# A change to a kernel

A Trainium2 kernel in raw Bass. Each change is traced through the code before it is run; then its result is given, and at the end why.

## The inputs

From the reference program:

~~~python
D_MODEL = 1024
BATCH = 1
SEQ = 512
DEPTH = 2
HEAD_DIM = 64
QBLOCK = 128
N_A = 8
N_B = 8
N_B_KV = 2
WINDOW = 128
N_C = 8
N_IDX = 8
D_IDX = 32
TOPK_MAX = 256
N_D = 8
Q_LORA = 256
KV_LORA = 128
QK_NOPE = 64
QK_ROPE = 32
V_DIM = 64
ROPE_THETA = 10000.0
REL_BUCKETS = 32
REL_MAX_EXACT = 16
REL_MAX_DIST = 128
REL_SLOTS = N_B + N_C
D_FF = 4 * D_MODEL
EPS = 1e-6
EVEN_SIZES = (N_A * HEAD_DIM, N_A * HEAD_DIM, N_A * HEAD_DIM, N_A,
              N_B * HEAD_DIM, N_B_KV * HEAD_DIM, N_B_KV * HEAD_DIM)
EVEN_IN = sum(EVEN_SIZES)
EVEN_OUT = N_A * HEAD_DIM + N_B * HEAD_DIM
ODD_SIZES = (N_C * HEAD_DIM, HEAD_DIM, HEAD_DIM,
             N_IDX * D_IDX, D_IDX, N_IDX,
             Q_LORA, KV_LORA, QK_ROPE)
ODD_IN = sum(ODD_SIZES)
ODD_OUT = N_C * HEAD_DIM + N_D * V_DIM
kernel_name = "hybrid_fox_swa_dsa_mla_trunk"
_drawn_inputs = setup_inputs
def setup_inputs(seed: int = 0) -> dict:
    key = jax.random.key(seed)
    ks = jax.random.split(key, 20)
    NE = (DEPTH + 1) // 2
    NO = DEPTH // 2
    f32 = jnp.float32
    def nrm(k, shape, fan_in):
        return jax.random.normal(k, shape, f32) * (fan_in ** -0.5)
    def gain(k, shape):
        return 1.0 + 0.02 * jax.random.normal(k, shape, f32)
    return {
        "x": jax.random.normal(ks[0], (BATCH, SEQ, D_MODEL), f32),
        "norm_mix_e": gain(ks[1], (NE, D_MODEL)),
        "w_in_e": nrm(ks[2], (NE, D_MODEL, EVEN_IN), D_MODEL),
        "b_forget": 2.0 + 0.5 * jax.random.normal(ks[3], (NE, N_A), f32),
        "sink_logits": 0.5 * jax.random.normal(ks[4], (NE, N_B), f32),
        "w_out_e": nrm(ks[5], (NE, EVEN_OUT, D_MODEL), EVEN_OUT),
        "norm_mix_o": gain(ks[6], (NO, D_MODEL)),
        "w_in_o": nrm(ks[7], (NO, D_MODEL, ODD_IN), D_MODEL),
        "norm_cq": gain(ks[8], (NO, Q_LORA)),
        "norm_ckv": gain(ks[9], (NO, KV_LORA)),
        "w_uq": nrm(ks[10], (NO, Q_LORA, N_D * (QK_NOPE + QK_ROPE)), Q_LORA),
        "w_ukv": nrm(ks[11], (NO, KV_LORA, N_D * (QK_NOPE + V_DIM)), KV_LORA),
        "w_out_o": nrm(ks[12], (NO, ODD_OUT, D_MODEL), ODD_OUT),
        "norm_mlp": gain(ks[13], (DEPTH, D_MODEL)),
        "w_mlp1": nrm(ks[14], (DEPTH, D_MODEL, D_FF), D_MODEL),
        "w_mlp2": nrm(ks[15], (DEPTH, D_FF, D_MODEL), D_FF),
        "rel_bias": 0.5 * jax.random.normal(ks[16], (REL_BUCKETS, REL_SLOTS), f32),
        "norm_final": gain(ks[17], (D_MODEL,)),
    }
def setup_inputs(seed=0):
    import zlib
    import numpy as np
    out = dict(_drawn_inputs(seed))
    spreads = {}
    factors = {'norm_mix_e': 4.436,
     'sink_logits': 8.0,
     'norm_mix_o': 5.97,
     'norm_cq': 8.0,
     'norm_ckv': 8.0,
     'norm_final': 2.868}
    for name, (base, spread) in spreads.items():
        noise = np.random.default_rng([zlib.crc32(name.encode()), seed]).standard_normal(out[name].shape)
        drawn = base * np.exp(spread * noise) if base else spread * noise
        out[name] = __import__('jax').numpy.asarray(drawn.astype(out[name].dtype))
    for name, factor in factors.items():
        out[name] = (out[name] * factor).astype(out[name].dtype)
    return out
~~~

## The kernel

This version passes the check below. Parts that the changes do not touch are left out, as marked.

~~~python
from contextlib import ExitStack
import numpy as np
import concourse.bass as bass
from concourse import mybir
F32 = mybir.dt.float32
F32R = mybir.dt.float32r
BF16 = mybir.dt.bfloat16
ALU = mybir.AluOpType
ACT = mybir.ActivationFunctionType
AX = mybir.AxisListType
P = 128
D = 1024
KT = D // P
S = 512
NQ = S // P
DFF = 4 * D
GROUPS = DFF // D
EPS = 1e-6
NEG = -1e30
TAKEN = -3e38
HD = 64
NH = 8
W = 128
# ... lines 24 to 30 stand in the diff
BUCKETS, MAX_EXACT, MAX_DIST = 32, 16, 128
EVEN_IN, ODD_IN = 2312, 1352
C_LEN, B_LEN = S + P - 1, 2 * W + P - 1
def shape_constants():
    def bucket(n):
        nf = np.float32(max(n, MAX_EXACT)) / np.float32(MAX_EXACT)
        large = MAX_EXACT + int(np.float32(np.log(nf)) / np.float32(np.log(MAX_DIST / MAX_EXACT))
                                * np.float32(BUCKETS - MAX_EXACT))
        return n if n < MAX_EXACT else min(large, BUCKETS - 1)
    onehot = np.zeros((BUCKETS + 1, 1024), np.float32)
    for i in range(C_LEN):
        dist = S - 1 - i
        onehot[bucket(dist) if dist >= 0 else BUCKETS, i] = 1
    for i in range(B_LEN):
        dist = 2 * W - 1 - i
        onehot[bucket(dist) if 0 <= dist < W else BUCKETS, C_LEN + i] = 1
    ident = np.eye(P, dtype=np.float32)
    hot = np.zeros((P, NH), np.float32)
    for q in range(4):
        hot[32 * q:32 * q + NH] = np.eye(NH)
    pos = np.arange(S, dtype=np.float32)
    inv = (np.float32(10000.0) ** (-np.arange(0, ROPE, 2, dtype=np.float32) / np.float32(ROPE))).astype(np.float32)
    ang = inv[:, None] * pos[None, :]
    cos, sin = np.cos(ang).astype(np.float32), np.sin(ang).astype(np.float32)
    rope = np.zeros((P, S), np.float32)
    rope[0:64] = 1
    rope[64:96] = np.concatenate([cos, cos])
    rope[96:128] = np.concatenate([-sin, sin])
    causal = np.where(np.arange(P)[None, :] <= np.arange(P)[:, None], 0, NEG).astype(np.float32)
    fixed = np.concatenate([ident, hot, ident[::-1], causal], axis=1)
    return {"c_onehot": onehot, "c_fixed": np.ascontiguousarray(fixed), "c_rope": rope}
N_CONST = 14
NORMS = ("mix_e", "mlp0", "mix_o", "cq", "ckv", "mlp1", "final")
NORM_TILES = (KT, KT, KT, 2, 1, KT, KT)
SQ_BEFORE = {k: sum(NORM_TILES[:i]) for i, k in enumerate(NORMS)}
ADD_BEFORE = {k: sum(NORM_TILES[:i]) - i for i, k in enumerate(NORMS)}
XG_BEFORE = {"mix_e": 0, "mlp0": KT, "mix_o": 2 * KT, "mlp1": 3 * KT, "final": 4 * KT}
def slab_plan():
# ... lines 69 to 71 left out
    odd = [("nar", 896), ("qi0", 640), ("qi1", 768), ("cq0", 936), ("cq1", 1064), ("ckv", 1192), ("kv", 512)] \
        + [(f"qc{i}", P * i) for i in range(4)]
    return even, odd
EVEN, ODD = slab_plan()
# ... lines 76 to 78 left out
N_IN1 = N_MLP0 + 2 * KT * GROUPS
N_OUT1 = N_IN1 + len(ODD)
N_MLP1 = N_OUT1 + KT
N_END = N_MLP1 + 2 * KT * GROUPS
NAR = N_IN1
GAIN = {"mix_e": 0, "mlp0": 8, "mix_o": 16, "mlp1": 24, "final": 32, "cq": 40, "ckv": 42}
N_GAIN = 43
def trunk(nc, x, norm_mix_e, w_in_e, b_forget, sink_logits, w_out_e, norm_mix_o, w_in_o, norm_cq, norm_ckv,
          w_uq, w_ukv, w_out_o, norm_mlp, w_mlp1, w_mlp2, rel_bias, norm_final,
          c_onehot, c_fixed, c_rope, out):
    with ExitStack() as ctx:
# ... lines 90 to 102 left out
        rstd_q = sb("rstd_q", [P, S])
# ... lines 104 to 113 left out
        rope = sb("rope", [P, S])
# ... lines 115 to 161 left out
        cq = (tiles(2), tiles(2))
        ckv = (take(S), take(S))
# ... lines 164 to 177 left out
        qc_raw = [rope[:, :], strip_raw[:, 0, :], strip_raw[:, 1, :], rstd[:, :]]
# ... lines 179 to 181 left out
        g_rows = rstd_q[0:N_GAIN, 0:P]
        table = rstd_q[0:BUCKETS + 1, P:P + 2 * NH]
        w_scaled = rstd_q[0:N_IDX, :]
# ... lines 185 to 198 left out
        slab_done = sem("slab_done")
        slab_taken = sem("slab_taken")
# ... lines 201 to 211 left out
        spread_done = sem("spread_done")
        norm_ready = sem("norm_ready")
# ... lines 214 to 277 left out
        def weights_of(n):
# ... lines 279 to 285 left out
            if N_IN1 <= n < N_OUT1:
                return block(w_in_o[0], ODD[n - N_IN1][1])
            return block(w_out_o[0], P * (n - N_OUT1))
# ... lines 289 to 328 left out
        def out_order(first):
            return list(range(KT)) if first == 0 else [4, 5, 6, 7, 0, 1, 2, 3]
        def head_steps(first, last):
            return range(first - (4 if attention(first) == "D" else 3), last)
        def latent(first, j):
            return first == 2 * NH <= j < 3 * NH
# ... lines 335 to 347 left out
        def _(sp):
# ... lines 349 to 396 left out
            for key, src in (("mix_e", norm_mix_e[0]), ("mlp0", norm_mlp[0]), ("mix_o", norm_mix_o[0]),
                             ("mlp1", norm_mlp[1]), ("final", norm_final), ("cq", norm_cq[0]), ("ckv", norm_ckv[0])):
# ... lines 399 to 405 left out
            sp.dma_start(rope[:, :], c_rope).then_inc(consts_loaded, 16)
# ... lines 407 to 425 left out
            for n in range(N_IN1, N_OUT1 + 4):
# ... lines 427 to 430 left out
            for n in range(N_OUT1 + 4, N_MLP1):
# ... lines 432 to 440 left out
        def _(pe):
# ... lines 442 to 459 left out
            def slab_tiles(n, ks, whole):
                pe.wait_ge(w_hi, n + 1)
                pe.wait_ge(w_lo, n + 1)
                for k in ks:
                    cols = slice(P * k, P * (k + 1))
                    last = product(pj(n)[:, :], (wh[:, n % 2, cols], wl[:, n % 2, cols]), (xh[:, k, :], xl[:, k, :]),
                                   start=k == whole[0], stop=k == whole[-1])
                if ks[-1] == whole[-1]:
                    last.then_inc(slab_done, 1)
            def sum_squares(norm):
                if norm == "ckv":
                    pe.wait_ge(norm_ready, NORMS.index(norm))
                    pe.wait_ge(sq_ready, SQ_BEFORE[norm] + 1)
                else:
                    pe.wait_ge(sq_added, ADD_BEFORE[norm] + NORM_TILES[NORMS.index(norm)] - 1)
                for a in range(NQ):
                    last = mm(bank[0][:, a:a + 1], sqsum[:, P * a:P * (a + 1)], ones[:, 0:1], start=True, stop=True)
                last.then_inc(sum_ready, 1)
            def spread(norm):
                pe.wait_ge(diag_ready, NORMS.index(norm) + 1)
                mm(bank[0][:, :], ones[:, :], sq[:, 0, :], start=True, stop=True).then_inc(spread_done, 1)
            def turn_values(n, b):
                pe.wait_ge(slab_taken, n + 1)
# ... lines 483 to 486 left out
            def mlp_group(n0, H0, norm, g):
                base = n0 + 16 * g
                for s in range(2 * KT):
                    n = base + s
                    pe.wait_ge(slab_taken, n - 3)
                    if s < KT:
                        wait = (lambda k: pe.wait_ge(xg_lo, XG_BEFORE[norm] + k + 1)) if s == 0 else None
                        part = {0: lambda: sum_squares(norm), 1: lambda: spread(norm)}.get(s) if isinstance(g, int) else None
# ... lines 495 to 564 left out
            def turn_probs(j):
                slot = j % 2
                if j == 0:
                    pe.wait_ge(slab_taken, N_OUT0)
                if j == 2 * NH:
                    pe.wait_ge(slab_taken, N_OUT1)
# ... lines 571 to 575 left out
                for i, (kt, b, col, q0, nq) in enumerate(parts):
                    if (i == 0 or parts[i - 1][1] != b):
                        before = [x for x in range(j) if x // (2 * NH) == j // (2 * NH) and any(bb == b for bb, _ in pt_banks(x))]
                        if before:
                            x = before[-1]
                            k = [bb for bb, _ in pt_banks(x)].index(b)
# ... lines 582 to 596 left out
            def values(j):
# ... lines 598 to 600 left out
                for i, (kt, b, col, q0, nq) in enumerate(pt_parts(j)):
                    k = [bb for bb, _ in pt_banks(j)].index(b)
# ... lines 603 to 613 left out
            def latent_query(h):
# ... lines 615 to 619 left out
                if h == 2:
                    pe.wait_ge(slab_taken, N_OUT1)
                for k in range(2):
                    last = product(latent_banks(h)[0][:, :],
                                   (wuq[0][:, k, P * h:P * (h + 1)], wuq[1][:, k, P * h:P * (h + 1)]),
                                   (cq[0][:, k, :], cq[1][:, k, :]), start=k == 0, stop=k == 1)
                last.then_inc(dq_ready, 1)
            def latent_key(h):
                if h == 0:
                    pe.wait_ge(norm_ready, NORMS.index("ckv") + 1)
                if h >= 2:
                    pe.wait_ge(dq_taken, 2 * h + 1)
                product(latent_banks(h)[1][0:64, :], (wuk[0][:, HD * h:HD * (h + 1)], wuk[1][:, HD * h:HD * (h + 1)]),
                        ckv).then_inc(dq_ready, 1)
            def heads(first, last, steps):
                for s in steps:
                    if first <= s + 2 < last:
                        scores(s + 2)
                    if latent(first, s + 4):
                        latent_query((s + 4) % NH)
                    if first <= s:
                        values(s)
                    if first <= s + 1 < last:
                        turn_probs(s + 1)
                    if latent(first, s + 4):
                        latent_key((s + 4) % NH)
            def out_projection(n0, first, last):
                order = out_order(first)
                pe.wait_ge(o_lo, last - 2)
                slab_tiles(n0, order[:-1], order)
# ... lines 650 to 652 left out
                if early:
                    slab_tiles(n0 + 1, order[:early], order)
                pe.wait_ge(o_lo, last)
                slab_tiles(n0, order[-1:], order)
                slab_tiles(n0 + 1, order[early:], order)
                for n in range(n0 + 2, n0 + KT):
                    if n >= n0 + 4:
                        pe.wait_ge(slab_taken, n - 3)
                    slab_tiles(n, order, order)
# ... lines 662 to 679 left out
            for n in range(N_OUT0):
# ... lines 681 to 683 left out
                if n >= 4:
                    pe.wait_ge(slab_taken, n - 3)
                if n == N_OUT0 - 1:
                    pe.wait_ge(p_lo, len(EVEN) - 4)
                    heads(0, 2 * NH, steps0[:2])
                width = NH if name == "fa" else P
                dst = pj(n)[0:NH, :] if name == "fa" else pj(n)[:, :]
                part = {0: lambda: sum_squares("mix_e"), 1: lambda: spread("mix_e")}.get(n)
                slab(n, n % 2, dst, (xh, xl), (lambda k: pe.wait_ge(xg_lo, k + 1)) if n == 0 else None, width,
                     part, KT - 1 if n == 0 else 3)
                prev = EVEN[n - 1][0] if n else ""
                if prev in ("va0", "va1", "va2", "va3", "vb"):
                    v = [e[0] for e in EVEN if e[0][0] == "v"].index(prev)
                    if v >= 2:
                        pe.wait_ge(p_lo, n - 2)
                    turn_values(n - 1, 1 + v % 2)
            heads(0, 2 * NH, steps0[2:-1])
            out_projection(N_OUT0, 0, 16)
            mlp(N_MLP0, 0, "mlp0")
            def input_slab(i, norm_part=None, after=KT - 1):
                n = N_IN1 + i
                pe.wait_ge(slab_taken, n - 3)
                slab(n, n % 2, pj(n)[:, :], (xh, xl), (lambda k: pe.wait_ge(xg_lo, 2 * KT + k + 1)) if i == 0 else None,
                     norm_part=norm_part, after=after)
            input_slab(0, lambda: sum_squares("mix_o"), 4)
            input_slab(1, lambda: spread("mix_o"), 3)
            input_slab(2)
            input_slab(3)
            pe.wait_ge(wi_scaled, 1)
            for a in range(NQ):
                last = nc.tensor.transpose(bank[3][:, 8 * a:8 * a + 8], w_scaled[:, P * a:P * (a + 1)],
                                           ident[0:8, 0:8])
            last.then_inc(wi_turned, 1)
            pe.wait_ge(p_lo, len(EVEN) + 3)
            for i in range(N_IDX):
                r = 32 * (i % 4)
                for blk in (1, 2, 3):
                    if i:
                        pe.wait_ge(relu_ready, 3 * (i - 1) + blk)
                    w = SC[blk][1]
# ... lines 724 to 729 stand in the diff
                    pe.wait_ge(low_lo, KT)
                if a >= 2:
# ... lines 732 to 742 stand in the diff
            latent_values(0)
            latent_values(1)
            input_slab(9, lambda: heads(2 * NH, 4 * NH, steps1[:1]), 3)
            latent_values(2)
            latent_values(3)
            input_slab(10, lambda: heads(2 * NH, 4 * NH, steps1[1:2]), 3)
            heads(2 * NH, 4 * NH, steps1[2:-1])
            out_projection(N_OUT1, 16, 32)
            mlp(N_MLP1, KT * GROUPS, "mlp1")
            pe.wait_ge(slab_taken, N_END)
            sum_squares("final")
            pe.wait_ge(xg_hi, XG_BEFORE["final"] + KT)
            for a in range(NQ):
                for half in range(2):
                    i = 2 * a + half
                    if i >= 6:
                        pe.wait_ge((fin_v, fin_a)[half], (i - 6) // 2 + 1)
                    for k in range(4):
                        last = nc.tensor.transpose(bank[1 + i % 6][:, P * k:P * (k + 1)],
                                                   xT[:, 4 * half + k, P * a:P * (a + 1)], ident[:, :])
                    last.then_inc(fin_turned, 1)
        @block.scalar
        def _(act):
            def copy(dst, src, scale=1.0):
                return nc.scalar.activation(dst, src, ACT.Copy, scale=scale)
            def split(slot, loaded, free, width=P):
                act.wait_ge(raw_loaded[slot], loaded)
                if free is not None:
                    act.wait_ge(slab_done, free)
                copy(wh[:, slot, 0:KT * width], raw[:, slot, 0:KT * width]).then_inc(w_hi, 1)
            def split_slab(n):
                if n < N_END:
                    split(n % 2, raw_count(n), n - 1 if n >= 2 else None, NH if n == 0 else P)
            def square(norm, m, src, wait=None):
                if wait is not None:
                    act.wait_ge(*wait)
                if m == 0:
                    if NORMS.index(norm):
                        act.wait_ge(sum_ready, NORMS.index(norm))
# ... lines 782 to 787 left out
            def root(norm):
                act.wait_ge(rec_ready, NORMS.index(norm) + 1)
# ... lines 790 to 792 left out
            def projected(p, name, n):
                t = tbuf[:, n % 2, :]
                if name[0] == "v":
                    v = [e[0] for e in EVEN if e[0][0] == "v"].index(name)
# ... lines 797 to 808 left out
                act.wait_ge(slab_taken, n + 1)
# ... lines 810 to 829 left out
                elif name[0:2] == "cq" or name == "ckv":
                    norm = name[0:2] if name[0:2] == "cq" else name
                    m = int(name[2]) if norm == "cq" else 0
                    square(norm, m, t)
                    g = GAIN[norm] + m
                    copy(cq[0][:, m, :] if norm == "cq" else ckv[0], t, gain[:, g:g + 1]).then_inc(p_hi, 1)
# ... lines 836 to 840 left out
            def forget_gate(p):
# ... lines 842 to 847 left out
                copy(fl[0:NH, :], rstd_q[0:NH, :]).then_inc(p_hi, 1)
# ... lines 849 to 851 left out
            def mlp_group(n0, H0, g, norm=None, low=False):
                for s in range(2 * KT):
# ... lines 854 to 859 left out
                    elif norm:
                        m = s - KT
                        square(norm, m, xT[:, m, :], (slab_taken, n + 1))
# ... lines 863 to 892 left out
            def heads(first, last, steps):
                for s in steps:
                    if first <= s + 3 < last and attention(s + 3) in "BC":
                        strip(s + 3)
                    if latent(first, s + 1):
                        factors_of_sums(s + 1)
                    if first <= s:
# ... lines 900 to 904 left out
                    if latent(first, s + 3):
# ... lines 906 to 908 left out
                    if first == 2 * NH and 0 <= s - first < 4:
                        i = s - first
                        act.wait_ge(slab_taken, N_OUT1 - 3 + i)
                        copy(qc[0][:, i, :], qc_raw[i]).then_inc(qc_hi, 1)
                    if first <= s + 2 < last:
# ... lines 914 to 925 left out
                    if first <= s:
# ... lines 927 to 929 left out
                    if latent(first, s + 4):
# ... lines 931 to 933 left out
            def out_projection(n0, norm):
                for m in range(KT):
                    n = n0 + m
                    act.wait_ge(slab_done, n + 1)
                    split_slab(n + 2)
                    square(norm, m, xT[:, m, :], (slab_taken, n + 1))
# ... lines 940 to 962 left out
            split_slab(0)
            split_slab(1)
            act.wait_ge(x_copied, 2 * NQ)
            act.wait_ge(setup_act, 1)
            for m in range(KT):
                normed_hi("mix_e", m)
                square("mix_e", m, xT[:, m, :])
            root("mix_e")
            steps = head_steps(0, 2 * NH)
            for n in range(N_OUT0):
                if n == N_OUT0 - 1:
                    heads(0, 2 * NH, steps[:2])
                split_slab(n + 2)
                if 0 < n <= len(EVEN) - 4:
                    projected(n - 1, EVEN[n - 1][0], n - 1)
            heads(0, 2 * NH, steps[2:3])
            for n in range(N_OUT0 - 4, N_OUT0):
                projected(n, EVEN[n][0], n)
            heads(0, 2 * NH, steps[3:])
            out_projection(N_OUT0, "mlp0")
            mlp(N_MLP0, 0, "mlp0", "mix_o", low=True)
            p0 = len(EVEN)
            root("mix_o")
            split_slab(N_IN1 + 2)
            split_slab(N_IN1 + 3)
            projected(p0, "nar", N_IN1)
            projected(p0 + 1, "qi0", N_IN1 + 1)
            split_slab(N_IN1 + 4)
            projected(p0 + 2, "qi1", N_IN1 + 2)
            split_slab(N_IN1 + 5)
            projected(p0 + 3, "cq0", N_IN1 + 3)
            for i in range(N_IDX):
                for blk in (1, 2, 3):
                    c0, w = SC[blk]
                    act.wait_ge(idx_ready, 3 * i + blk)
                    if i:
                        act.wait_ge(idx_added, 3 * (i - 1) + blk)
                    else:
# ... lines 1001 to 1006 stand in the diff
            last.then_inc(kr_hi, 1)
            def latent_values_hi(a):
                act.wait_ge(diag_ready, NORMS.index("ckv") + 1)
# ... lines 1010 to 1019 stand in the diff
                if i == 8:
                    root("ckv")
                    projected(p0 + 6, "kv", N_IN1 + 6)
                if i == 9:
                    latent_values_hi(0)
                    latent_values_hi(1)
                    heads(2 * NH, 4 * NH, steps[:1])
                if i == 10:
                    latent_values_hi(2)
                    latent_values_hi(3)
                    heads(2 * NH, 4 * NH, steps[1:2])
                split_slab(n + 2)
            heads(2 * NH, 4 * NH, steps[2:])
            out_projection(N_OUT1, "mlp1")
            mlp(N_MLP1, KT * GROUPS, "mlp1", "final")
            root("final")
            act.wait_ge(fin_ready, 1)
            for a in range(NQ):
                act.wait_ge(fin_turned, 2 * a + 2)
                if a >= 2:
                    act.wait_ge(out_stored[a % 2], 16)
                copy(otok[:, a % 2, 512:1024], bank[1 + (2 * a + 1) % 6][:, :], fin[:, 3, a:a + 1]).then_inc(fin_a, 1)
        @block.gpsimd
        def _(pool):
            def sub(dst, a, b):
                return nc.gpsimd.tensor_tensor(dst, a, b, ALU.subtract)
            def split(slot, n, width=P):
                pool.wait_ge(w_hi, n + 1)
                c = slice(0, KT * width)
                sub(wl[:, slot, c], raw[:, slot, c], wh[:, slot, c].bitcast(F32)).then_inc(w_lo, 1)
            def mlp(n0, groups):
                with pool.Fori(0, groups) as g:
                    for s in range(2 * KT):
                        split((n0 + s) % 2, 16 * g + (n0 + s))
            def low(m):
                src, dst = low_pieces()[m]
                pool.wait_ge(low_hi, m + 1)
# ... lines 1057 to 1074 left out
                    sub(strip_l[:, slot, 0:width], strip_raw[:, slot, 0:width],
                        strip_h[:, slot, 0:width].bitcast(F32)).then_inc(prep_ready, 1)
            def heads(first, last, steps):
                for s in steps:
                    if first == 2 * NH and 0 <= s - first < 4:
                        i = s - first
                        pool.wait_ge(qc_hi, i + 1)
                        sub(qc[1][:, i, :], qc_raw[i], qc[0][:, i, :].bitcast(F32)).then_inc(qc_lo, 1)
                    if first <= s + 3 < last and s + 3 >= 2:
                        prepare(s + 3)
                    if latent(first, s + 3):
                        split_key(s + 3)
                    if latent(first, s + 4):
                        rotate_query(s + 4)
                        split_query(s + 4)
            def rotate_query(j):
                h = j % NH
                if h:
                    pool.wait_ge(dq_lo, 2 * h)
                else:
                    pool.wait_ge(w_lo, N_OUT1)
                pool.wait_ge(dq_taken, 2 * h + 1)
                nc.gpsimd.tensor_tensor(tbuf[64:96, 0, :], tbuf[64:96, 0, :], sq[64:96, 0, :], ALU.add).then_inc(dq_t, 1)
            def split_query(j):
                h, slot = j % NH, j % 2
                pool.wait_ge(dq_hi, 2 * h + 1)
                pool.wait_ge(dq_t, h + 1)
                sub(qd[1][0:96, slot, :], tbuf[0:96, 0, :], qd[0][0:96, slot, :].bitcast(F32)).then_inc(dq_lo, 1)
            def split_key(j):
                h, slot = j % NH, j % 2
                pool.wait_ge(dq_hi, 2 * h + 2)
                sub(kd[1][0:HD, slot, :], tbuf[0:HD, 1, :], kd[0][0:HD, slot, :].bitcast(F32)).then_inc(dq_lo, 1)
            for n in range(N_OUT0 + 2):
                if n in (N_OUT0 - 4, N_OUT0 - 3):
                    prepare(n - (N_OUT0 - 4))
                split(n % 2, n, NH if n == 0 else P)
            heads(0, 2 * NH, head_steps(0, 2 * NH))
# ... lines 1112 to 1118 stand in the diff
                    low(m)
            pool.wait_ge(idx_added, 3 * N_IDX)
            for blk in (1, 2, 3):
                c0 = SC[blk][0] + P * blk
                last = nc.gpsimd.affine_select(out=score[:, c0:c0 + P], in_=score[:, c0:c0 + P], compare_op=ALU.is_ge,
# ... lines 1124 to 1130 stand in the diff
                if n == N_OUT1:
                    heads(2 * NH, 4 * NH, steps[1:2])
            heads(2 * NH, 4 * NH, steps[2:])
            for n in range(N_OUT1 + 2, N_MLP1):
                split(n % 2, n)
            mlp(N_MLP1, GROUPS)
        @block.vector
        def _(dve):
            v = nc.vector
            own = Steps(dve, step_v)
            def f(ap):
                return ap.bitcast(F32)
            def sub(dst, a, b):
                return v.tensor_tensor(dst, a, f(b), ALU.subtract)
            def token_factors(norm, sums):
                width = {"cq": Q_LORA, "ckv": KV_LORA}.get(norm, D)
                ms, b, y = fin[:, 0, :], fin[:, 1, :], fin[:, 2, :]
                i = NORMS.index(norm) + 1
                dve.wait_ge(sum_ready, i)
                own.link(v.tensor_scalar(ms, sums, 1.0 / width, EPS, ALU.mult, ALU.add))
                v.reciprocal(b, ms).then_inc(rec_ready, 1)
                dve.wait_ge(root_ready, i)
                own.link(v.scalar_tensor_tensor(b, y, -0.5, y, ALU.mult, ALU.mult))
                own.link(v.tensor_tensor(b, b, ms, ALU.mult))
                own.link(v.scalar_tensor_tensor(fin[:, 3, :], b, 1.5, y, ALU.add, ALU.mult))
            def spread_factors(norm):
                token_factors(norm, bank[0][:, 0:NQ])
                for a in range(NQ):
                    last = v.tensor_scalar(sq[:, 0, P * a:P * (a + 1)], ident, fin[:, 3, a:a + 1], None, ALU.mult)
                last.then_inc(diag_ready, 1)
            def take_factors(norm, dst, factor=None):
                dve.wait_ge(spread_done, NORMS.index(norm) + 1)
                if factor is None:
                    last = v.tensor_copy(dst, bank[0][:, :])
                else:
                    last = v.tensor_tensor(dst, bank[0][:, :], factor, ALU.mult)
                last.then_inc(norm_ready, 1)
                dve.wait_ge(norm_ready, NORMS.index(norm) + 1)
            def rsqrt(norm, dst):
                spread_factors(norm)
                take_factors(norm, dst)
            def take_slab(n, scale=1.0, dst=None):
                dve.wait_ge(slab_done, n + 1)
                rank = n if n < N_OUT0 else len(EVEN) + n - N_IN1
                if rank >= 3 and dst is None:
                    dve.wait_ge(p_lo, rank - 1)
                v.scalar_tensor_tensor(tbuf[:, n % 2, :] if dst is None else dst, pj(n)[:, :], scale, rstd[:, :], ALU.mult, ALU.mult)\
                    .then_inc(slab_taken, 1)
# ... lines 1179 to 1189 left out
            def projected(p, name, n):
                t = tbuf[:, n % 2, :]
                dve.wait_ge(p_hi, p + 1)
                if name == "fa":
                    own.link(sub(fl[32:32 + NH, :], rstd_q[0:NH, :], fl[0:NH, :]))
# ... lines 1195 to 1222 left out
                elif name[0:2] == "cq" or name == "ckv":
                    norm = "cq" if name[0:2] == "cq" else "ckv"
                    m = int(name[2]) if norm == "cq" else 0
                    hi, lo = (cq[0][:, m, :], cq[1][:, m, :]) if norm == "cq" else ckv
                    g = GAIN[norm] + m
                    if m:
                        add_squares("cq", 1)
# ... lines 1230 to 1236 left out
            def forget_gate():
                t0, t1, s0, s1, q0 = tbuf[0:NH, 0, :], tbuf[0:NH, 1, :], sq[0:NH, 0, :], sq[0:NH, 1, :], rstd_q[0:NH, :]
                dve.wait_ge(slab_done, 1)
                own.link(v.tensor_tensor(t0, pj(0)[0:NH, :], rstd[0:NH, :], ALU.mult))
                v.tensor_scalar(t0, t0, bfor[:, :], None, ALU.add).then_inc(slab_taken, 1)
                dve.wait_ge(slab_taken, 1)
# ... lines 1243 to 1255 left out
            def mlp_group(n0, H0, g, norm=None):
                for s in range(2 * KT):
# ... lines 1258 to 1260 left out
                    if s < KT:
                        H = 8 * g + (H0 + s)
                        t, h = tbuf[:, s % 2, :], sq[:, s % 2, :]
                        v.tensor_tensor(t, ps, rstd[:, :], ALU.mult).then_inc(slab_taken, 1)
                        dve.wait_ge(slab_taken, n + 1)
# ... lines 1266 to 1270 left out
                    else:
                        m = s - KT
                        v.tensor_tensor(xT[:, m, :], ps, xT[:, m, :], ALU.add).then_inc(slab_taken, 1)
# ... lines 1274 to 1283 left out
            def out_projection(n0, norm):
                for m in range(KT):
                    dve.wait_ge(slab_done, n0 + m + 1)
                    v.tensor_tensor(xT[:, m, :], pj(n0 + m)[:, :], xT[:, m, :], ALU.add).then_inc(slab_taken, 1)
                    if m:
                        add_squares(norm, m)
                    normed_lo(norm, m)
            def maxima(j):
                if j >= 2:
                    dve.wait_ge(exp_done, 3 * (j - 1))
                us = units(j)
                for i, (blk, b, col, w, _) in enumerate(us):
                    dve.wait_ge(scores_ready, 3 * j + b + 1)
                    m = v.reduce_max(negmax[:, j % 2, blk:blk + 1], bank[b][:, col:col + w], AX.X, negate=True)
                    if i + 1 == len(us) or us[i + 1][1] != b:
                        m.then_inc(max_ready, 1)
            def sums(j):
                dve.wait_ge(exp_done, 3 * (j + 1))
                if j >= 2:
                    if attention(j - 2) == "D":
                        dve.wait_ge(diag_made, 4 * ((j - 2) % NH + 1))
                    else:
                        dve.wait_ge(probs_ready, normed_before(j - 1))
                v.reciprocal(rsum[:, j % 2, :], expsum[:, j % 2, :]).then_inc(rsum_ready, 1)
            def normalise(j):
                sums(j)
                dve.wait_ge(rsum_ready, j + 1)
                for blk, _, _, w, pc in units(j):
                    pr = probs[:, j % 2, pc:pc + w]
                    v.tensor_scalar(pr, pr, rsum[:, j % 2, blk:blk + 1], None, ALU.mult).then_inc(probs_ready, 1)
            def outputs_lo(j):
                tile, r = out_tile(j)
                dve.wait_ge(o_hi, j + 1)
                sub(xl[r:r + HD, tile, :], out_bank(j)[r:r + HD, :], xh[r:r + HD, tile, :]).then_inc(o_lo, 1)
            def heads(first, last, steps):
                for s in steps:
                    if first <= s:
                        for k, (b, w) in enumerate(pt_banks(s)):
                            dve.wait_ge(pt_hi, pt_before(s) + k + 1)
                            c = slice(PT_COL[b], PT_COL[b] + w)
                            sub(probT_l[:, c], bank[b][:, 0:w], probT_h[:, c]).then_inc(pt_lo, 1)
                    if first <= s + 2 < last:
                        maxima(s + 2)
                    if first <= s + 1 < last and attention(s + 1) != "D":
# ... lines 1328 to 1337 stand in the diff
                        take_latent_key(s + 4)
                    if first == 2 * NH and s + 2 - first == ROUNDS - EARLY_ROUNDS:
                        v.tensor_scalar(mask_c[:, :], score[:, :], 0.5 * TAKEN, NEG, ALU.is_gt, ALU.mult)\
                            .then_inc(mask_ready, 1)
            def take_latent_query(j):
                h = j % NH
                scale = float((HD + ROPE) ** -0.5)
                if h:
                    dve.wait_ge(dq_lo, 2 * h - 1)
                dve.wait_ge(dq_ready, 2 * h + 1)
                v.scalar_tensor_tensor(tbuf[0:96, 0, :], latent_banks(h)[0][0:96, :], scale, rstd_q[0:96, :], ALU.mult, ALU.mult)
                v.scalar_tensor_tensor(sq[64:96, 0, :], latent_banks(h)[0][96:128, :], scale, rstd_q[96:128, :],
                                       ALU.mult, ALU.mult).then_inc(dq_taken, 1)
            def take_latent_key(j):
                h = j % NH
                if h:
                    dve.wait_ge(dq_lo, 2 * h)
                dve.wait_ge(dq_ready, 2 * h + 2)
                v.tensor_tensor(tbuf[0:HD, 1, :], latent_banks(h)[1][0:HD, :], rstd_k[0:HD, :], ALU.mult).then_inc(dq_taken, 1)
            def top8():
                for blk in (1, 2, 3):
                    c0, w = SC[blk]
                    last = v.max(best8[:, blk - 1, :], score[:, c0:c0 + w])
                own.link(last)
                for blk in (1, 2, 3):
                    c0, w = SC[blk]
                    last = v.match_replace(score[:, c0:c0 + w], best8[:, blk - 1, :], score[:, c0:c0 + w], TAKEN)
                own.link(last)
            def rotate(t, dst):
                a, b = sq[64:96, 0, :], sq[64:96, 1, :]
                v.tensor_tensor(a, t[64:96, :], rope[64:96, :], ALU.mult)
                own.link(v.tensor_tensor(b, t[96:128, :], rope[96:128, :], ALU.mult))
                return v.tensor_tensor(dst, a, b, ALU.add)
            v.memset(sinks[:, :, :], NEG)
            v.memset(table[BUCKETS:BUCKETS + 1, :], NEG)
            v.memset(ones[:, :], 1.0)
            v.memset(fl[0:64, :].bitcast(F32), 0.0)
            v.memset(fl[64:128, :].bitcast(F32), 1.0)
# ... lines 1376 to 1385 left out
            for n in range(1, len(EVEN) - 4):
                take_slab(n, HD ** -0.5 if EVEN[n][0][0] == "q" else 1.0)
                projected(n - 1, EVEN[n - 1][0], n - 1)
            projected(len(EVEN) - 5, "vb", len(EVEN) - 5)
            steps = head_steps(0, 2 * NH)
            dve.wait_ge(spread_done, 1)
            dve.wait_ge(bias_stored, 16)
            for i in range(4):
                if i == 3:
                    heads(0, 2 * NH, steps[:2])
                take_slab(N_OUT0 - 4 + i, HD ** -0.5, qb_raw[i])
            heads(0, 2 * NH, steps[2:3])
            for n in range(N_OUT0 - 4, N_OUT0):
                projected(n, EVEN[n][0], n)
            heads(0, 2 * NH, steps[3:])
            out_projection(N_OUT0, "mlp0")
            mlp(N_MLP0, 0, "mlp0", "mix_o")
            p0 = len(EVEN)
            rsqrt("mix_o", rstd[:, :])
            take_slab(N_IN1)
            dve.wait_ge(slab_taken, N_IN1 + 1)
            rotate(tbuf[:, N_IN1 % 2, :], kr32).then_inc(kr_rotated, 1)
            for i in (1, 2):
                take_slab(N_IN1 + i)
                projected(p0 + i - 1, ODD[i - 1][0], N_IN1 + i - 1)
            take_slab(N_IN1 + 3)
            projected(p0 + 2, "qi1", N_IN1 + 2)
            dve.wait_ge(wi_turned, 1)
            v.tensor_copy(widx[:, :, :].rearrange("p a b -> p (a b)"), bank[3][:, 0:NQ * N_IDX]).then_inc(widx_ready, 1)
            dve.wait_ge(widx_ready, 1)
            dve.wait_ge(low_lo, KT)
            projected(p0 + 3, "cq0", N_IN1 + 3)
            for i in range(N_IDX):
                for blk in (1, 2, 3):
                    c0, w = SC[blk]
                    dve.wait_ge(relu_ready, 3 * i + blk)
                    wcol = widx[:, blk, i:i + 1]
                    if i == 0:
                        e = v.tensor_scalar(score[:, c0:c0 + w], relu[:, c0:c0 + w], wcol, None, ALU.mult)
                    else:
                        dve.wait_ge(idx_added, 3 * (i - 1) + blk)
# ... lines 1427 to 1432 stand in the diff
            last.then_inc(kr_ready, 1)
            dve.wait_ge(causal_cut, 1)
            def latent_values_lo(a):
                dve.wait_ge(dv_hi, a + 1)
# ... lines 1437 to 1457 stand in the diff
                if i == 8:
                    take_factors("ckv", rstd_k[:, :])
                    latent_values_lo(0)
                    latent_values_lo(1)
                if i == 9:
                    latent_values_lo(2)
                    latent_values_lo(3)
                for _ in range(ROUNDS_AT[i]):
                    top8()
            heads(2 * NH, 4 * NH, steps[2:])
            out_projection(N_OUT1, "mlp1")
            mlp(N_MLP1, KT * GROUPS, "mlp1", "final")
            token_factors("final", bank[0][:, 0:NQ])
            v.tensor_copy(fin[:, 0, :], fin[:, 3, :]).then_inc(fin_ready, 1)
            for a in range(NQ):
                dve.wait_ge(fin_turned, 2 * a + 1)
                if a >= 2:
                    dve.wait_ge(out_stored[a % 2], 16)
                v.tensor_scalar(otok[:, a % 2, 0:512], bank[1 + (2 * a) % 6][:, :], fin[:, 3, a:a + 1], None, ALU.mult)\
                    .then_inc(fin_v, 1)
_INS = ["x", "norm_mix_e", "w_in_e", "b_forget", "sink_logits", "w_out_e", "norm_mix_o", "w_in_o", "norm_cq",
        "norm_ckv", "w_uq", "w_ukv", "w_out_o", "norm_mlp", "w_mlp1", "w_mlp2", "rel_bias", "norm_final"]
def kernel(**inputs):
    import concourse.bacc as bacc
    from concourse.bass_utils import run_bass_kernel_spmd
    nc = bacc.Bacc("TRN2", target_bir_lowering=False, num_devices=1)
    given = {name: np.ascontiguousarray(inputs[name]) for name in _INS}
    given.update(shape_constants())
    arrays, args = {}, []
    for name, a in given.items():
        arrays[f"in_{name}"] = a
        args.append(nc.dram_tensor(f"in_{name}", a.shape, mybir.dt.from_np(a.dtype), kind="ExternalInput").ap())
    out = nc.dram_tensor("out", (1, S, D), F32, kind="ExternalOutput").ap()
    trunk(nc, *args, out)
    result = run_bass_kernel_spmd(nc, [arrays], core_ids=[0])
    return result.results[0]["out"]
~~~

## The check

Each version is built for the chip and then run in the instruction-level simulator with its race detector on. The run must end, and the outputs must be finite and agree with the reference within bounds. A version can fail by a data race, a semaphore race, a deadlock, NaN or inf, wrong values, a read of memory that it has not written, or a refusal by the build. The simulator fills memory that was never written with NaN and refuses most reads of bytes that still belong to an earlier tile.

## Change 1, to the kernel above

~~~diff
--- before.py
+++ after.py
@@ -24,7 +24,7 @@
 N_IDX, D_IDX = 8, 32
 TOPK = min(256, S // 4)
 ROUNDS = TOPK // 8
-ROUNDS_AT = (0, 0, 0, 0, 1, 1, 2, 0, 1, 2, 2)
+ROUNDS_AT = (0, 0, 0, 0, 0, 1, 2, 1, 1, 2, 2)
 EARLY_ROUNDS = sum(ROUNDS_AT)
 ROPE = 32
 Q_LORA, KV_LORA = 256, 128
@@ -724,6 +724,10 @@
                     qs = slice(P * blk, P * (blk + 1))
                     product(bank[blk - 1][:, 0:w], (qi[0][r:r + 32, i // 4, qs], qi[1][r:r + 32, i // 4, qs]),
                             (ki[0][r:r + 32, 0:w], ki[1][r:r + 32, 0:w])).then_inc(idx_ready, 1)
+                n = N_IN1 + 4 + i // 4
+                if i % 4 == 0:
+                    pe.wait_ge(slab_taken, n - 3)
+                slab_tiles(n, [2 * (i % 4), 2 * (i % 4) + 1], range(KT))
             def latent_values(a):
                 if a == 0:
                     pe.wait_ge(p_lo, len(EVEN) + 6)
@@ -732,11 +736,11 @@
                     pe.wait_ge(dv_lo, a - 1)
                 ts = slice(P * a, P * (a + 1))
                 product(bank[1 + a % 2][:, :], (ckv[0][:, ts], ckv[1][:, ts]), wuv).then_inc(dv_ready, 1)
-            input_slab(4)
             pe.wait_ge(relu_ready, 3 * N_IDX)
-            input_slab(5, lambda: sum_squares("cq"))
-            input_slab(6, lambda: spread("cq"))
-            input_slab(7, lambda: sum_squares("ckv"), 5)
+            input_slab(6, lambda: sum_squares("cq"), 2)
+            input_slab(7, lambda: spread("cq"), 2)
+            pe.wait_ge(norm_ready, NORMS.index("cq") + 1)
+            sum_squares("ckv")
             pe.wait_ge(widx_ready, 1)
             turn_values(N_IN1 + 6, 3)
             input_slab(8, lambda: spread("ckv"))
@@ -1001,6 +1005,9 @@
                         act.wait_ge(low_lo, KT)
                     nc.scalar.activation(relu[:, c0:c0 + w], bank[blk - 1][:, 0:w], ACT.Relu,
                                          scale=float(D_IDX ** -0.5)).then_inc(relu_ready, 1)
+                if i == 5:
+                    split_slab(N_IN1 + 6)
+                    projected(p0 + 4, "cq1", N_IN1 + 4)
             act.wait_ge(kr_rotated, 1)
             for slot in range(2):
                 last = copy(kr[0][:, slot, :], kr32)
@@ -1010,10 +1017,8 @@
                 act.wait_ge(dv_ready, a + 1)
                 copy(vd[0][:, a, :], bank[1 + a % 2][:, :], fin[:, 3, a:a + 1]).then_inc(dv_hi, 1)
             steps = head_steps(2 * NH, 4 * NH)
-            for i in range(4, len(ODD)):
+            for i in range(5, len(ODD)):
                 n = N_IN1 + i
-                if i == 5:
-                    projected(p0 + 4, "cq1", n - 1)
                 if i == 6:
                     projected(p0 + 5, "ckv", n - 1)
                     root("cq")
@@ -1112,7 +1117,7 @@
             for n in range(N_OUT0 + 2, N_MLP0):
                 split(n % 2, n)
             mlp(N_MLP0, GROUPS - 1)
-            for n in range(N_IN1 - 2 * KT, N_IN1 + 6):
+            for n in range(N_IN1 - 2 * KT, N_IN1 + 7):
                 split(n % 2, n)
                 m = n - (N_IN1 - KT) - 2
                 if 0 <= m < KT:
@@ -1124,7 +1129,7 @@
                                                fill=NEG, base=0, pattern=[[-1, P]], channel_multiplier=1)
             last.then_inc(causal_cut, 1)
             steps = head_steps(2 * NH, 4 * NH)
-            for n in range(N_IN1 + 6, N_OUT1 + 2):
+            for n in range(N_IN1 + 7, N_OUT1 + 2):
                 split(n % 2, n)
                 if n == N_OUT1 - 1:
                     heads(2 * NH, 4 * NH, steps[:1])
@@ -1328,10 +1333,10 @@
                         normalise(s + 1)
                     if latent(first, s + 4):
                         take_latent_query(s + 4)
+                    if latent(first, s + 2):
+                        sums(s + 2)
                     if first == 2 * NH and 0 <= s + 2 - first < ROUNDS - EARLY_ROUNDS:
                         top8()
-                    if latent(first, s + 2):
-                        sums(s + 2)
                     if first <= s:
                         outputs_lo(s)
                     if latent(first, s + 4):
@@ -1427,6 +1432,10 @@
                         e = v.scalar_tensor_tensor(score[:, c0:c0 + w], relu[:, c0:c0 + w], wcol, score[:, c0:c0 + w],
                                                    ALU.mult, ALU.add)
                     e.then_inc(idx_added, 1)
+                if i == 4:
+                    take_slab(N_IN1 + 4)
+                if i == 5:
+                    projected(p0 + 4, "cq1", N_IN1 + 4)
             dve.wait_ge(kr_hi, 1)
             for slot in range(2):
                 last = sub(kr[1][:, slot, :], kr32, kr[0][:, slot, :])
@@ -1437,21 +1446,19 @@
                 v.scalar_tensor_tensor(vd[1][:, a, :], bank[1 + a % 2][:, :], fin[:, 3, a:a + 1], f(vd[0][:, a, :]),
                                        ALU.mult, ALU.subtract).then_inc(dv_lo, 1)
             steps = head_steps(2 * NH, 4 * NH)
-            for i in range(4, len(ODD)):
+            for i in range(5, len(ODD)):
                 n = N_IN1 + i
                 if i >= 9:
                     heads(2 * NH, 4 * NH, steps[i - 9:i - 8])
+                if i == 7:
+                    take_factors("cq", rstd_q[:, :], rope[:, :])
                 if i < 7:
                     take_slab(n)
                 else:
                     take_slab(n, HD ** -0.5, qc_raw[i - 7])
-                if i == 4:
-                    projected(p0 + 4, "cq1", n)
                 if i == 5:
                     projected(p0 + 5, "ckv", n)
                     spread_factors("cq")
-                if i == 6:
-                    take_factors("cq", rstd_q[:, :], rope[:, :])
                 if i == 7:
                     spread_factors("ckv")
                     projected(p0 + 6, "kv", n - 1)
~~~

### Trace

1. The diff, in order.
- `ROUNDS_AT`: entry 4 goes 1→0 and entry 7 goes 0→1.
- PE index loop: gains two-tile pieces of slabs N_IN1+4 and +5 (`pj`, `slab_done`, `slab_taken`).
- PE: `input_slab(4)` and `(5)` go. cq sums move into slab 6 and cq spread into slab 7. ckv sums come after slab 7, behind a `norm_ready` wait.
- ScalarE index loop: at i == 5 gains `split_slab(N_IN1 + 6)` and `projected("cq1")`. Its later loop starts at 5.
- GpSimd: the split of slab N_IN1+6 moves ahead of the `idx_added` wait and the `affine_select`.
- VectorE heads: `sums` goes before `top8`.
- VectorE index loop: takes slab 4 at i == 4 and projects cq1 at i == 5. Its later loop starts at 5, and `take_factors("cq")` moves to i == 7, ahead of `take_slab`.

2. Does the number of top-k rounds change? The old sum is 1+1+2+0+1+2+2 = 9, and the new one is 0+1+2+1+1+2+2 = 9. `TOPK` is min(256, 128) = 128, so `ROUNDS` = 16 and seven rounds stay in heads. The VectorE loop from 5 skips only entry 4, now zero. All 16 rounds run.

3. Are the split slabs complete? Trips i = 0, 1, 2, 3 issue k = (0,1), (2,3), (4,5), (6,7) for n = N_IN1+4. Trips 4 to 7 do the same for N_IN1+5. `start` holds only at k = 0 and `stop` at k = 7. `ks[-1] == whole[-1]` holds at i = 3 and i = 7, so `slab_done` becomes N_IN1+5 and then N_IN1+6. Each slab is counted once and in order, as `input_slab(4)` and `(5)` did.

4. Can the interleaved index products clear the open slab's accumulation? They write `bank[blk - 1]`, banks 0 to 2, and bank 3 held the index weights. The definition of `pj` is left out. Four-deep reuse (`slab_taken, n - 3`) fits the remaining four banks. By the Trainium skill's PSUM page, `first_mm` clears bits only in its own bank, so an open group in another bank survives. The passing code likewise held an open slab across `sum_squares`, which writes bank 0. The waits of `slab_tiles` on `w_hi` and `w_lo` at n+1 cover both halves of the weights.

5. Are weights for slabs 4, 5 and 6 available without a cycle? ScalarE splits +4 and +5 before its index loop. The +5 split needs `slab_done` N_IN1+4, the end of slab 3. At ScalarE i = 5, the +6 split waits for `slab_done` N_IN1+5, reached at PE i = 3. It overwrites the slot of slab 4, which is then fully read. GpSimd waits for `w_hi` N_IN1+7 before writing `wl`, so it inherits that order. Its `low` calls end at n = N_IN1+1. No GpSimd action needed by index trips 0 to 5 stands behind the +6 split. SP's load lines are partly left out; their printed range still has the same slab order.

6. Trace cq1. VectorE at i = 4, after its adds, waits for `slab_done` N_IN1+5, given by PE i = 3. Its rank is len(EVEN)+4, so it waits for `p_lo` len(EVEN)+3: qi1, the former content of that `tbuf` slot, is finished. ScalarE at i = 5 first does relus that need adds of i = 4, then waits for `slab_taken` N_IN1+5. VectorE precedes that take with only the i = 4 adds, all fed. ScalarE then raises `p_hi`, and VectorE at i = 5 consumes it after relus 16 to 18. PE's i = 6 products need relu 16 to 18, which ScalarE issued before the projection. There is no cycle.

7. Does doing cq1 before the kr copies overwrite `kr32`? Slab 4's `tbuf` slot was already overwritten by slab 2, and `kr32` is read later from its own name. The allocations of `kr32`, `relu`, and the destination of `square` are left out. Nothing printed shows an overlap, though this is the least visible point.

8. The norm sequence follows. PE keeps `relu_ready` 24 before touching bank 0. In slab 6 it waits for the cq `sq_added`, which VectorE i = 5 of the index loop supplied. The sum raises `sum_ready` to 4. VectorE at later i = 5 takes slab 5 and needs `p_hi` for ckv. ScalarE at i = 6 squares ckv after `sum_ready` 4. Before that, ScalarE's i = 5 split of +7 needs slab 5 done, true since PE i = 7. VectorE then makes cq's diagonal, with ScalarE's root following its ckv projection. This chain ends at `diag_ready` 4.

9. PE slab 7 needs GpSimd's +7 split, behind `idx_added` 24, already reached. The spread waits for `diag_ready` 4 and writes bank 0. VectorE i = 6 takes slab 6, which does not depend on that spread. At i = 7 it waits for `spread_done`, reads bank 0 and raises `norm_ready` to 4. PE waits exactly for 4 before writing ckv sums into bank 0. Neither a bank 0 conflict nor a cycle arises: slab 7 finishes before PE asks for `norm_ready`.

10. `qc_raw[0]` is `rope`, so is rope overwritten while the cq factors are formed? `take_factors("cq", rstd_q, rope)` now comes before `take_slab` at i = 7 and ends with a wait on its own `norm_ready` increment. The write to rope follows the completed read. `w_scaled`, inside `rstd_q`, was turned before the index loop, with `wi_turned` waited on.

11. VectorE at i = 7 then waits for `sum_ready` 5. PE gives it after slab 7, needing ckv's `sq_ready` from ScalarE i = 6. ScalarE's root of ckv at i = 8 follows its +9 split, which needs only slab 7 done. The kv turn on PE needs `slab_taken` N_IN1+7, already given at VectorE i = 6. `sq[:, 0]` is rewritten only after cq's `spread_done`.

12. Do later splits stay complete? ScalarE's trips 5 to 10 split +7 to +12. GpSimd ends its first range at +6 and starts the next at +7, continuing through N_OUT1+1. No slab is missing or doubled.

13. Could `sums` before `top8` deadlock or race? `top8` has no cross-engine wait and touches `score` and `best8`; `sums` writes `rsum`, guarded by `diag_made`, or by `probs_ready` for the first two heads. Anything `sums` waits for was already required before `outputs_lo`. The mask comes at s+2-first = 7, after the last in-head round at 6, whose final write is linked.

14. The cq factor and its rope overwrite are the riskiest visible access, closed by the `norm_ready` wait inside `take_factors`. No fault follows from the printed lines. The residual risk is aliasing or an SP wait in lines left out. The forecast is a pass.

Verdict before the run: it passes the check (chance of passing: 80 in 100).

### Result

The version passed the check.

## Why change 1 passed

A near version failed with a data race:

~~~text
RaceCondition: Single-core race (core 0)
READ(rope) without proper synchronization with prior op WRITE(rope) which is DVE instruction #549, but this READ is only synchronized with DVE instructions through #548.
Prior Instruction I-8980 : DVE TensorScalarPtr wait:S[slab_done]>=99 out=[dt.float32@rope_set:[[512, 128], [1, 512]]] in=[dt.float32@bank6_set:[[512, 128], [1, 512]], 0.125, dt.float32@rstd_set:[[512, 128], [1, 512]]] op0=AluOpType.mult reverse0=False op1=AluOpType.mult reverse1=False apply_transpose=False is_tensor_scalar_addr=False is_scalar_tensor_tensor=True is_tensor_tensor_scan=False negate_second_output=False  update:S[slab_taken]++1
[cut]
~~~

From that version to this one:

~~~diff
--- before.py
+++ after.py
@@ -1451,4 +1451,6 @@
                 if i >= 9:
                     heads(2 * NH, 4 * NH, steps[i - 9:i - 8])
+                if i == 7:
+                    take_factors("cq", rstd_q[:, :], rope[:, :])
                 if i < 7:
                     take_slab(n)
@@ -1459,5 +1461,4 @@
                     spread_factors("cq")
                 if i == 7:
-                    take_factors("cq", rstd_q[:, :], rope[:, :])
                     spread_factors("ckv")
                     projected(p0 + 6, "kv", n - 1)
~~~

The easiest place to break is the VectorE trip `i == 7`. Its `take_slab(n, HD ** -0.5, qc_raw[i - 7])` writes into `qc_raw[0]`, which is `rope[:, :]`. `take_factors("cq", rstd_q[:, :], rope[:, :])` needs the original rotary table from those same bytes. PE now issues `spread("cq")` inside slab 7, and the factors are taken in that trip. This version puts `take_factors` ahead of `take_slab`, and its closing `dve.wait_ge(norm_ready, NORMS.index(norm) + 1)` makes the read complete before `rope` is written.

The near version put it after. The message names the prior write as a DVE instruction waiting for `slab_done` 99, scale 0.125, output `rope`. That is `take_slab` with `HD ** -0.5`. The following read of `rope` was synchronised only through #548, while the write is #549. `take_slab` only increments `slab_taken`, and the next wait, on `spread_done`, does not cover it. A wait there would not restore the table, since the bytes would already hold the slab (values not run).

Bank 0 also holds by order. PE waits for `norm_ready` at 4 before the ckv sums overwrite the cq spread that VectorE reads.

The rule that an overlapping same-engine read on VectorE needs synchronization with the prior write comes from the message. The Trainium skill's VectorE page agrees that the DRAIN does not make a same-engine read-after-write safe.

The trace in hindsight. Step 10 decided it: it saw that `qc_raw[0]` is `rope`, asked whether the factors still read the table, and closed it with the new order and the `norm_ready` wait. The near run confirms that this was the live hazard. Step 9 rightly closed bank 0 with the wait for 4.

Steps 4, 5, 7 and 11 lean partly on left-out lines: the definition of `pj`, SP's loads, the home of `kr32` and the destination of `square`. The pass settles these doubts for the simulator. The message's bank 6 for this slab also fits step 4's remaining four banks. Nothing here was run on a chip.

To carry over. When a take of factors is moved past a slab take, check whether the slab's destination is an alias of the table the factors read. The read must come first in the code, with a wait or an explicit drain between it and the overwrite.
